# A change to a kernel

A Trainium2 kernel in raw Bass. Each change is traced through the code before it is run; then its result is given, and at the end why.

## The inputs

From the reference program:

~~~python
D_MODEL = 1024
BATCH = 1
SEQ = 1024
DEPTH = 1
PLE_DIM = 256
N_HEADS = 16
N_KV_HEADS = 2
HEAD_DIM = 64
GROUP = N_HEADS // N_KV_HEADS
ATTN_WIDTH = N_HEADS * HEAD_DIM
KV_WIDTH = N_KV_HEADS * HEAD_DIM
CONV_WIDTH = D_MODEL
CONV_KERNEL = 31
WINDOW = 128
BLOCK = 128
ROPE_DIM = HEAD_DIM // 4
ROPE_THETA = 500000.0
N_BRANCH = 2
EPS = 1e-6
MAX_POS_OFFSET = 1024
COL_SIZES = (CONV_WIDTH, CONV_WIDTH, CONV_WIDTH,
             ATTN_WIDTH, KV_WIDTH, KV_WIDTH, ATTN_WIDTH,
             D_MODEL, D_MODEL)
IN_WIDTH = sum(COL_SIZES)
kernel_name = "hybrid_conformer_conv_swa_sink_gated_merge"
_drawn_inputs = setup_inputs
def setup_inputs(seed: int = 0) -> dict:
    key = jax.random.key(seed)
    ks = jax.random.split(key, 20)
    f32 = jnp.float32
    x = jax.random.normal(ks[0], (BATCH, SEQ, D_MODEL), f32)
    p = jax.random.normal(ks[1], (DEPTH, BATCH, SEQ, PLE_DIM), f32)
    offsets = jax.random.randint(ks[2], (BATCH, 1), 0, MAX_POS_OFFSET, dtype=jnp.int32)
    positions = offsets + jnp.arange(SEQ, dtype=jnp.int32)[None, :]
    w_in = jax.random.normal(ks[3], (DEPTH, D_MODEL, IN_WIDTH), f32) * D_MODEL ** -0.5
    ln_pre = 1.0 + 0.05 * jax.random.normal(ks[4], (DEPTH, D_MODEL), f32)
    ln_post = 1.0 + 0.05 * jax.random.normal(ks[5], (DEPTH, D_MODEL), f32)
    w_dw = jax.random.normal(ks[6], (DEPTH, CONV_KERNEL, CONV_WIDTH), f32) * CONV_KERNEL ** -0.5
    b_dw = 0.02 * jax.random.normal(ks[7], (DEPTH, CONV_WIDTH), f32)
    conv_ln_g = 1.0 + 0.05 * jax.random.normal(ks[8], (DEPTH, CONV_WIDTH), f32)
    conv_ln_b = 0.02 * jax.random.normal(ks[9], (DEPTH, CONV_WIDTH), f32)
    w_pw = jax.random.normal(ks[10], (DEPTH, CONV_WIDTH, CONV_WIDTH), f32) * CONV_WIDTH ** -0.5
    sinks = 0.5 * jax.random.normal(ks[11], (DEPTH, N_HEADS), f32)
    w_br_conv = jax.random.normal(ks[12], (DEPTH, CONV_WIDTH, D_MODEL), f32) * CONV_WIDTH ** -0.5
    w_br_attn = jax.random.normal(ks[13], (DEPTH, ATTN_WIDTH, D_MODEL), f32) * ATTN_WIDTH ** -0.5
    w_out = jax.random.normal(ks[14], (DEPTH, D_MODEL, D_MODEL), f32) * D_MODEL ** -0.5
    w_ple_gate = jax.random.normal(ks[15], (DEPTH, D_MODEL, D_MODEL), f32) * D_MODEL ** -0.5
    w_ple_proj = jax.random.normal(ks[16], (DEPTH, PLE_DIM, D_MODEL), f32) * PLE_DIM ** -0.5
    return {"x": x, "p": p, "positions": positions, "w_in": w_in, "ln_pre": ln_pre,
            "ln_post": ln_post, "w_dw": w_dw, "b_dw": b_dw, "conv_ln_g": conv_ln_g,
            "conv_ln_b": conv_ln_b, "w_pw": w_pw, "sinks": sinks, "w_br_conv": w_br_conv,
            "w_br_attn": w_br_attn, "w_out": w_out, "w_ple_gate": w_ple_gate,
            "w_ple_proj": w_ple_proj}
def setup_inputs(seed=0):
    import zlib
    import numpy as np
    out = dict(_drawn_inputs(seed))
    spreads = {}
    factors = {'conv_ln_b': 4.323, 'sinks': 8.0}
    for name, (base, spread) in spreads.items():
        noise = np.random.default_rng([zlib.crc32(name.encode()), seed]).standard_normal(out[name].shape)
        drawn = base * np.exp(spread * noise) if base else spread * noise
        out[name] = __import__('jax').numpy.asarray(drawn.astype(out[name].dtype))
    for name, factor in factors.items():
        out[name] = (out[name] * factor).astype(out[name].dtype)
    return out
~~~

## The kernel

This version passes the check below. Parts that the changes do not touch are left out, as marked.

~~~python
from contextlib import ExitStack
import concourse.bass as bass
from concourse import mybir
F32 = mybir.dt.float32
F32R = mybir.dt.float32r
I32 = mybir.dt.int32
U32 = mybir.dt.uint32
ALU = mybir.AluOpType
ACT = mybir.ActivationFunctionType
AX_X = mybir.AxisListType.X
P = 128
D = 1024
S = 1024
KT = D // P
HALF = 512
PLE_KT = 2
TAPS = 31
PAD = TAPS - 1
HEADS = 16
NB = S // P
HD = 64
# ... lines 22 to 28 left out
Q0 = 34
C0 = 42
D0 = 50
E0 = 58
F0 = 66
G0 = 74
H0 = 82
I0 = 98
TILES = 114
WTILES = 98
PLE_STEPS = 2
COL = {name: 8 * j for j, name in enumerate(("ln_pre", "ln_post", "ln_g", "ln_b", "b_dw"))}
COL_TAPS = 40
COL_INV = COL_TAPS + KT * TAPS
COL_SGN = COL_INV + 1
NCOL = COL_SGN + 1
def build(nc, dram):
    with ExitStack() as ctx:
        def sem(name):
            return ctx.enter_context(nc.semaphore(name))
        KB = 1024
        start = (nc.sbuf_base + 31) // 32 * 32
        RA, RB, RC, RD, RE = (start + 32 * KB * j for j in range(5))
        W = start + 160 * KB
        G = W + 24 * KB
        def at(name, shape, dt, offset):
            return nc.alloc_sbuf_tensor_at(name, [P] + shape, dt, offset=offset)
        h_hi = at("h_hi", [KT, S], F32R, RA)
        h_lo = at("h_lo", [KT, S], F32R, RB)
        ple_out = at("ple_out", [KT, S], F32, RB)
        conv = at("conv", [KT, S], F32, RC)
        qo = at("qo", [KT, S], F32, RD)
# ... lines 61 to 68 stand in the diff
        sin_t = at("sin_t", [S], F32, RE + 16 * KB)
        rtmp = at("rtmp", [S], F32, RE + 20 * KB)
        v_t = at("v_t", [S], F32, RE + 24 * KB)
        k_raw = at("k_raw", [S], F32, RE + 28 * KB)
# ... lines 73 to 77 left out
        o_hi = at("o_hi", [KT, S], F32R, RE)
        o_lo = at("o_lo", [KT, S], F32R, RD)
        merged = at("merged", [KT, S], F32, RA)
        c_hi = at("c_hi", [KT, S], F32R, RB)
        c_lo = at("c_lo", [KT, S], F32R, RC)
# ... lines 83 to 88 left out
        x1_lo = at("x1_lo", [KT, S], F32R, RD)
        result = at("result", [KT, S], F32, RA)
        w_raw = at("w_raw", [2, KT * P], F32, W)
        w_hi = at("w_hi", [2, KT * P], F32R, W + 8 * KB)
# ... lines 93 to 98 stand in the diff
        work = at("work", [S], F32, G + 12 * KB)
        square = at("square", [HALF], F32, G + 14 * KB)
        q_blk = at("q_blk", [KT, P], F32, G + 12 * KB)
        sums = at("sums", [S], F32, G + 16 * KB)
        ident = at("ident", [P], F32, G + 20 * KB)
        ones = at("ones", [P], F32, G + 20 * KB + 512)
        upper = at("upper", [P], F32, G + 21 * KB)
        upper_q = at("upper_q", [P], F32, G + 21 * KB + 512)
        cols = at("cols", [NCOL], F32, G + 22 * KB)
# ... lines 108 to 113 left out
        half_g, half_b, mean_sq, rstd, expo = (names[n] for n in ("half_g", "half_b", "mean_sq", "rstd", "expo"))
        sinks, smax, nmax, esink, denom, rden = (names[n] for n in ("sinks", "smax", "nmax", "esink", "denom", "rden"))
        assert small <= nc.sbuf_usable_end
        psg = ctx.enter_context(nc.psum_tensor("psg", [P, 2, S], F32))
        psb = ctx.enter_context(nc.psum_tensor("psb", [P, 4, HALF], F32))
# ... lines 119 to 123 left out
        w_hi_ready = sem("w_hi_ready")
        w_lo_ready = sem("w_lo_ready")
        tile_done = sem("tile_done")
        ps_free = [sem("ps_free0"), sem("ps_free1")]
        spilled = [sem("spilled0"), sem("spilled1")]
        ple_spilled = [sem(f"ple_spilled{k}") for k in range(KT)]
        gate_loaded = [sem("gate_loaded0"), sem("gate_loaded1")]
        tanh_ready = sem("tanh_ready")
        gated = sem("gated")
        vec = sem("vec")
        pool_own = sem("pool_own")
        sq_made = sem("sq_made")
# ... lines 136 to 143 left out
        var_summed = sem("var_summed")
# ... lines 145 to 148 left out
        bcast_done = sem("bcast_done")
        full_ready = sem("full_ready")
        hi_ready = sem("hi_ready")
        lo_ready = sem("lo_ready")
        conv_done = sem("conv_done")
        csum_done = sem("csum_done")
# ... lines 155 to 158 left out
        mean_done = sem("mean_done")
        centred = sem("centred")
        qk_raw = sem("qk_raw")
        rope_done = sem("rope_done")
# ... lines 163 to 172 left out
        pt_ready = sem("pt_ready")
        pv_done = sem("pv_done")
        o_ready = sem("o_ready")
        ln_scaled = sem("ln_scaled")
        ln_tanh = sem("ln_tanh")
        ln_full = sem("ln_full")
# ... lines 179 to 183 left out
        banks01 = psb[:, 0:2, :].rearrange("p b s -> p (b s)")
        def score_banks(gp):
            return psb[:, 2 * (gp % 2):2 * (gp % 2) + 2, :].rearrange("p b (h k) -> p (b h) k", h=2)
        def col(name, k):
            return cols[:, k + COL[name]:k + COL[name] + 1]
        class Chain:
            def __init__(self, eng, s):
                self.eng, self.s, self.base, self.n = eng, s, 0, 0
            def step(self, ins):
                ins.then_inc(self.s, 1)
                self.n += 1
            def wait(self):
                self.eng.wait_ge(self.s, self.base + self.n)
            def enter(self, i, per, first=0):
                self.before, self.per = self.base + self.n, per
                self.base, self.n = (i - first) * per + self.before, 0
            def leave(self, times):
                assert self.n == self.per, (self.n, self.per)
# ... lines 202 to 207 stand in the diff
            def load_weights(step, slot, need=None):
                if need is not None:
                    sp.wait_ge(w_lo_ready, need)
                sp.dma_start(w_raw[:, slot, :], WALL[:, step, :]).then_inc(w_loaded[slot], 16)
# ... lines 212 to 214 left out
            for k in range(3):
                sp.dma_start(conv[:, k, :], XT[:, k, :]).then_inc(x_loaded[k], 16)
            load_weights(1, 1)
            for k in range(3, KT):
                sp.dma_start(conv[:, k, :], XT[:, k, :]).then_inc(x_loaded[k], 16)
# ... lines 220 to 239 left out
        def _(pe):
# ... lines 241 to 254 left out
            def first_pair():
                order = [(0, 0)] + [(slot, k - slot) for k in range(1, KT - 2) for slot in range(2)]
                order += [(0, KT - 2), (0, KT - 1)] + [(1, k) for k in range(KT - 3, KT)]
                for slot, k in order:
# ... lines 259 to 263 left out
                    for n, (w, r) in enumerate(((w_hi, h_hi), (w_lo, h_hi), (w_hi, h_lo))):
                        for h in range(2):
                            mm = nc.tensor.matmul(psg[:, slot, h * HALF:(h + 1) * HALF], w[:, slot, k * P:(k + 1) * P],
# ... lines 267 to 270 left out
            def tile(a2, j, rhs_hi, rhs_lo, ready=None, halves=(0, 1), beside=None):
                pe.wait_ge(w_lo_ready, a2 * 2 + (j + PLE_STEPS + 1))
                pe.wait_ge(ps_free[j], a2 + 4)
                product(j, rhs_hi, rhs_lo, ready, wslot=j, halves=halves, beside=beside)
            def pairs(first, last, rhs_hi, rhs_lo, ready=None, halves=(0, 1)):
                with pe.Fori(first // 2, last // 2) as i:
                    tile(i, 0, rhs_hi, rhs_lo, ready, halves)
                    tile(i, 1, rhs_hi, rhs_lo, None, halves)
            def norm_pair(first, rhs_hi, rhs_lo, ready, half, n):
# ... lines 280 to 287 left out
                tile(first // 2, 1, rhs_hi, rhs_lo, None, (half,), roots)
            def mean_square(ready, count, blocks=range(NB)):
                pe.wait_ge(ready, count)
                for c in blocks:
# ... lines 292 to 300 stand in the diff
            def p_tile_ready(k):
                pe.wait_ge(p_lo_ready, k + 1)
            pe.wait_ge(init_done, 1)
            for t in range(KT):
                if t % 4 == 0:
                    pe.wait_ge(w_lo_ready, t // 4 + 1)
                if t >= 2:
                    pe.wait_ge(ps_free[t % 2], t // 2)
                product(t % 2, p_hi, p_lo, kts=PLE_KT, wslot=t // 4, wk=(t % 4) * PLE_KT,
                        beside=p_tile_ready if t == 0 else None)
                if t == 4:
                    mean_square(sq_used, KT)
                if t == 5:
# ... lines 314 to 334 stand in the diff
                        pe.wait_ge(qk_ready, n * 2 + (3 if g or not first else 2))
                    for par in range(2):
                        if g == 1:
                            pe.wait_ge(prev_used, n * 4 + (par + 1))
                        elif not first and par == 0:
                            pe.wait_ge(pt_ready, n * 4)
                        elif not first:
                            pe.wait_ge(o_ready, n * 2)
                        for j in range(4):
# ... lines 344 to 346 left out
                            mm = nc.tensor.matmul(psb[:, 2 * par + j // 2, c + (P if first else 0):c + 2 * P],
# ... lines 348 to 350 left out
                def transposes(g):
# ... lines 352 to 356 left out
                    for gp in (2 * g, 2 * g + 1):
                        for j in range(4):
                            mm = nc.tensor.transpose(psb[:, gp % 2, j * P:(j + 1) * P], probs[:, 4 * gp + j, :], ident[:])
# ... lines 360 to 374 left out
            def attention(n, slot, c2, second=False):
                scores, _, _ = block_stages(n)
                _, last_transposes, last_outputs = block_stages(n - 1, second)
                def beside(k):
# ... lines 379 to 388 left out
            scores, _, _ = block_stages(0, True)
# ... lines 390 to 396 left out
            _, last_transposes, last_outputs = block_stages(NB - 1)
            def attention_end(k):
                if k == 2:
                    last_transposes(0)
                elif k == 4:
                    last_outputs(0)
# ... lines 403 to 414 stand in the diff
            pairs(H0, H0 + KT, m_hi, m_lo, 4 * KT, (0,))
            H1, I1 = H0 + KT, I0 + KT
            norm_pair(H1, m_hi, m_lo, None, 1, 3)
# ... lines 418 to 420 left out
            pairs(I1, TILES, x1_hi, x1_lo, 6 * KT, (1,))
        @block.gpsimd
        def _(pool):
# ... lines 424 to 487 stand in the diff
                act.nop(nofuse=True)
            def high(a2, j):
                act.wait_ge(w_loaded[j % 2], (a2 + j // 2) * 16 + 32)
                act.wait_ge(tile_done, a2 * 2 + (j + KT - 1))
                nc.scalar.activation(w_hi[:, j % 2, :], w_raw[:, j % 2, :], ACT.Copy).then_inc(w_hi_ready, 1)
            def product_done(a2, j):
                act.wait_ge(tile_done, a2 * 2 + (j + KT + 1))
            def read_out(a2, j):
                act.wait_ge(ps_free[j], a2 + 5)
            def split_high(dst, k, src, scale=1.0):
                settled()
                nc.scalar.activation(dst[:, k, :], src, ACT.Copy, scale=scale).then_inc(hi_ready, 1)
# ... lines 500 to 578 left out
            nc.scalar.activation(v_t[:], cos_t[:], ACT.Sin, scale=0.5).then_inc(sin_ready, 1)
            with act.Fori(1, KT) as i:
                glu_and_merge(i)
            product_done(K_TILE // 2, 0)
            nc.scalar.activation(k_raw[:], psg[:, 0, :], ACT.Copy).then_inc(qk_raw, 1)
            high(K_TILE // 2, 2)
# ... lines 585 to 595 stand in the diff
            query_pair(0)
            act.wait_ge(rope_done, 1)
            for g in range(2):
                for half in range(2):
                    act.dma_start(kdup[half * HD:(half + 1) * HD, g, :], k_raw[g * HD:(g + 1) * HD, :]).then_inc(k_dup, 16)
# ... lines 601 to 608 stand in the diff
            nc.scalar.activation(kblk[:, :, P:], kdup[:, :, 0:P], ACT.Copy).then_inc(qk_ready, 1)
            query_pair(KT // 2 - 1)
            act.wait_ge(rope_done, 1 + KT)
            nc.scalar.activation(q_blk[:, KT // 2:, :], qo[:, KT // 2:, 0:P], ACT.Copy).then_inc(qk_ready, 1)
            def load_qk(n):
                settled()
                nc.scalar.activation(q_blk[:], qo[:, :, bass.ds(n * P, P)], ACT.Copy).then_inc(qk_ready, 1)
                settled()
                nc.scalar.activation(kblk[:], kdup[:, :, bass.ds(n * P - P, 2 * P)], ACT.Copy).then_inc(qk_ready, 1)
# ... lines 618 to 625 left out
            def attention(n, first, last, c2, slot):
# ... lines 627 to 652 left out
                exps(3)
                product_done(c2, slot)
# ... lines 655 to 664 stand in the diff
                read_out(c2, slot)
                spill(GATES[:, n + KT, :], slot)
            c2 = C0 // 2
# ... lines 668 to 670 left out
            with act.Fori(1, NB // 2 - 1) as i:
                attention(i * 2, False, False, i + c2, 0)
                attention(i * 2 + 1, False, False, i + c2, 1)
            attention(NB - 2, False, False, c2 + NB // 2 - 1, 0)
# ... lines 675 to 709 stand in the diff
                    m = i * 2 + j
                    load_gate(m + KT, j, a2)
                    read_out(a2, j)
                    split_high(y_hi, m, work[:], 0.5)
                    high(a2, j + 2)
            with act.Fori(0, KT // 2) as i:
                a2 = i + G0 // 2
                for j in range(2):
                    m = i * 2 + j
                    load_gate(m + 2 * KT, j, a2)
                    act.wait_ge(full_ready, m + (2 * KT + 1))
                    split_high(m_hi, m, merged[:, m, :], 0.5)
                    high(a2, j + 2)
            def x_back(h, k):
                act.dma_start(ring_h[:, 0, k % 2, :], XT[:, k, h * HALF:(h + 1) * HALF]).then_inc(x_again[k % 2], 16)
            def ple_back(h, m, j):
                act.dma_start(ring_h[:, 1, j, :], PLE[:, m, h * HALF:(h + 1) * HALF]).then_inc(ple_loaded[j], 16)
            for k in range(2):
# ... lines 728 to 743 left out
            def gate_tile(a2, j, m, h, more=True, again=True):
                half = slice(h * HALF, (h + 1) * HALF)
                product_done(a2, j)
                act.wait_ge(gated, m + (h * KT + 1))
                if again:
                    ple_back(*again)
                nc.scalar.activation(tanh_h[:], psg[:, j, half], ACT.Tanh, scale=0.5).then_inc(ps_free[j], 1)
                if more:
                    high(a2, j + 2)
# ... lines 753 to 771 left out
        def _(dve):
            own = Chain(dve, vec)
# ... lines 774 to 797 stand in the diff
                if k == 0:
                    nc.vector.tensor_copy(sums[:], sq[:]).then_inc(sq_used, 1)
# ... lines 800 to 811 stand in the diff
                if k < KT:
                    stt(conv[:, k, :], conv[:, k, :], col("ln_pre", k), banks01, ALU.mult, ALU.mult).then_inc(full_ready, 1)
# ... lines 814 to 819 stand in the diff
            own.step(nc.vector.tensor_scalar(cos_t[:], v_t[:], cols[:, COL_INV:COL_INV + 1], None, ALU.mult))
            own.wait()
            own.step(nc.vector.tensor_scalar(sin_t[:], cos_t[:], 0.15915494309189535, MAGIC, ALU.mult, ALU.add))
            own.wait()
            own.step(nc.vector.tensor_scalar(sin_t[:], sin_t[:], MAGIC, None, ALU.subtract))
            for part in TWO_PI:
                own.wait()
# ... lines 827 to 851 stand in the diff
                dve.wait_ge(trig_ready, 2)
                dve.nop(nofuse=True)
                nc.vector.stream_shuffle(rtmp[:], psg[:, slot, :], swap).then_inc(ps_free[slot], 1)
                dve.wait_ge(ps_free[slot], free)
                own.step(nc.vector.tensor_tensor(rtmp[:], rtmp[:], sin_t[:], ALU.mult))
# ... lines 857 to 873 stand in the diff
                def maxima(gp):
                    hs = slice(4 * gp, 4 * gp + 4)
                    dve.wait_ge(cur_copied, n * 4 + (gp + 1))
                    if first:
                        stt(probs[:, hs, :], heads(upper_q[:], 4), NEG, probs[:, hs, :], ALU.mult, ALU.add).then_inc(prev_used, 1)
# ... lines 879 to 902 left out
                def split_window(g):
                    for gp in (2 * g, 2 * g + 1):
# ... lines 905 to 911 left out
                        own.wait()
                        nc.vector.tensor_tensor(cur, ps, prev, ALU.subtract).then_inc(pt_ready, 1)
# ... lines 914 to 917 left out
                normalise(0)
                split_window(0)
# ... lines 920 to 930 stand in the diff
                own.enter(i, 2 * 16, 1)
# ... lines 932 to 975 stand in the diff
                    m = i * 2 + j
# ... lines 977 to 982 stand in the diff
            own.step(nc.vector.memset(sums[:], 0.0))
            own.wait()
            def add_square(a2, j, m, h):
                half = slice(h * HALF, (h + 1) * HALF)
                dve.wait_ge(ps_free[j], a2 + 5)
                dve.wait_ge(sq_used, m + (h + 1) * KT)
                nc.vector.tensor_tensor(sums[:, half], sums[:, half], square[:], ALU.add).then_inc(sq_used, 1)
            def x1_full(h, k):
                half = slice(h * HALF, (h + 1) * HALF)
                dve.wait_ge(bcast_done, 3 + h)
# ... lines 993 to 1006 left out
            def gate_tile(a2, j, m, h):
                half = slice(h * HALF, (h + 1) * HALF)
                dve.wait_ge(ps_free[j], a2 + 5)
                dve.wait_ge(ple_loaded[j], (a2 - (I0 // 2 - 1)) * 16)
                dve.wait_ge(out_ready, m + (h * KT + 1))
                stt(square[:], tanh_h[:], 1.0, ring_h[:, 1, j, :], ALU.add, ALU.mult).then_inc(gated, 1)
                dve.wait_ge(gated, m + (h * KT + 2))
# ... lines 1014 to 1025 stand in the diff
            dve.sem_inc(out_ready, 1)
            for m in range(KT):
                if m == 0:
# ... lines 1029 to 1038 stand in the diff
           w_pw, sinks, w_br_conv, w_br_attn, w_out, w_ple_gate, w_ple_proj):
    import numpy as np
    import concourse.bacc as bacc
# ... lines 1042 to 1047 left out
    first = np.stack([glu, val, gconv, gattn], axis=2).reshape(P, 4 * KT, KT * P)
# ... lines 1049 to 1052 left out
    taps = np.asarray(w_dw)[0].reshape(TAPS, KT, P).transpose(2, 1, 0).reshape(P, KT * TAPS)
# ... lines 1054 to 1056 left out
    cols = np.concatenate([per_tile(a) for a in (ln_pre, ln_post, conv_ln_g, conv_ln_b, b_dw)] +
# ... lines 1058 to 1078 left out
~~~

## The check

Each version is built for the chip and then run in the instruction-level simulator with its race detector on. The run must end, and the outputs must be finite and agree with the reference within bounds. A version can fail by a data race, a semaphore race, a deadlock, NaN or inf, wrong values, a read of memory that it has not written, or a refusal by the build. The simulator fills memory that was never written with NaN and refuses most reads of bytes that still belong to an earlier tile.

## Change 1, to the kernel above

~~~diff
--- before.py
+++ after.py
@@ -61,8 +61,8 @@
         p_raw = at("p_raw", [PLE_KT, S], F32, RD)
         p_hi = at("p_hi", [PLE_KT, S], F32R, RD + 8 * KB)
         p_lo = at("p_lo", [PLE_KT, S], F32R, RD + 16 * KB)
-        u_off = RD + 24 * KB
-        u = at("u", [PAD + S], F32, u_off)
+        u_size = (4 * (PAD + S) + 31) // 32 * 32
+        u = [at(f"u{j}", [PAD + S], F32, RD + 32 * KB - u_size * (2 - j)) for j in range(2)]
         kdup = at("kdup", [2, S], F32, RE)
         vkeys = at("vkeys", [NB, P], F32, RE + 8 * KB)
         cos_t = at("cos_t", [S], F32, RE + 12 * KB)
@@ -93,6 +93,7 @@
         w_lo = at("w_lo", [2, KT * P], F32R, W + 16 * KB)
         tanh_t = at("tanh_t", [S], F32, G)
         diag = at("diag", [NB, P], F32, G)
+        diag_ln = at("diag_ln", [NB, P], F32, G + 4 * KB)
         tanh_h = at("tanh_h", [HALF], F32, G + 2 * KB)
         ring_h = at("ring_h", [2, 2, HALF], F32, G + 4 * KB)
         ring = at("ring", [2, S], F32, G + 4 * KB)
@@ -202,6 +203,8 @@
                 self.base, self.n = self.before + self.per * times, 0
         def x1_beside(m):
             return range((m - 2) * 3 // 2, min(KT, (m - 1) * 3 // 2)) if m >= 2 else ()
+        def norm_beside(m):
+            return ((0,), (1, 2), (3,), (4, 5), (6,), (7,), (), ())[m]
         block = ctx.enter_context(nc.Block())
         @block.sync
         def _(sp):
@@ -292,9 +295,9 @@
                     mm = nc.tensor.matmul(psb[:, 2, c:c + 1], sums[:, c * P:(c + 1) * P], ones[:, 0:1],
                                           start=True, stop=True)
                 mm.then_inc(msq_done, 1)
-            def broadcast(n, banks=(0, 1)):
+            def broadcast(n, banks=(0, 1), source=diag):
                 pe.wait_ge(diag_ready, n)
-                dg = diag[:].rearrange("p c q -> p (c q)")
+                dg = source[:].rearrange("p c q -> p (c q)")
                 for h, bank in enumerate(banks):
                     mm = nc.tensor.matmul(psb[:, bank, :], ones[:], dg[:, h * HALF:(h + 1) * HALF], start=True, stop=True)
                 mm.then_inc(bcast_done, 1)
@@ -314,21 +317,16 @@
                     broadcast(1)
             first_pair()
             pairs(A0 + 2, Q0, h_hi, h_lo)
-            def conv_mean_and_values(k):
+            def turn_values(k):
                 if k != 1:
                     return
-                pe.wait_ge(csum_done, KT + 1)
-                for h in range(2):
-                    mm = nc.tensor.matmul(psb[:, h, :], ones[:], sums[:, h * HALF:(h + 1) * HALF], start=True, stop=True)
-                mm.then_inc(mean_done, 1)
                 pe.wait_ge(ps_free[1], 4 + V_TILE // 2 + 1)
                 for c in range(NB):
                     mm = nc.tensor.transpose(psb[:, 2 + c // 4, (c % 4) * P:(c % 4 + 1) * P], v_t[:, c * P:(c + 1) * P], ident[:])
                 mm.then_inc(v_turned, 1)
             tile(Q0 // 2, 0, h_hi, h_lo)
-            tile(Q0 // 2, 1, h_hi, h_lo, beside=conv_mean_and_values)
+            tile(Q0 // 2, 1, h_hi, h_lo, beside=turn_values)
             pairs(Q0 + 2, C0, h_hi, h_lo)
-            pe.wait_ge(centred, KT)
             def block_stages(n, first=False):
                 def scores(g):
                     if g == 0 or first:
@@ -403,12 +401,20 @@
                     last_transposes(1)
                 elif k == 6:
                     last_outputs(1)
-                elif k == 7:
-                    pe.wait_ge(o_ready, 2 * NB)
-                    mean_square(var_summed, KT + 1)
+            def conv_mean(k):
+                if k != 1:
+                    return
+                pe.wait_ge(csum_done, KT + 1)
+                pe.wait_ge(pt_ready, 4 * NB)
+                pe.wait_ge(o_ready, 2 * NB)
+                for h in range(2):
+                    mm = nc.tensor.matmul(psb[:, h, :], ones[:], sums[:, h * HALF:(h + 1) * HALF], start=True, stop=True)
+                mm.then_inc(mean_done, 1)
             tile(D0 // 2, 0, h_hi, h_lo, beside=attention_end)
-            tile(D0 // 2, 1, h_hi, h_lo, beside=lambda k: broadcast(2) if k == 4 else None)
-            pairs(D0 + 2, E0, h_hi, h_lo)
+            tile(D0 // 2, 1, h_hi, h_lo, beside=conv_mean)
+            pairs(D0 + 2, D0 + 6, h_hi, h_lo)
+            tile(D0 // 2 + 3, 0, h_hi, h_lo, beside=lambda k: mean_square(var_summed, KT + 1) if k == 1 else None)
+            tile(D0 // 2 + 3, 1, h_hi, h_lo, beside=lambda k: broadcast(2, source=diag_ln) if k == 1 else None)
             pairs(E0, F0, o_hi, o_lo, KT)
             pairs(F0, G0, c_hi, c_lo, 2 * KT)
             pairs(G0, H0, y_hi, y_lo, 3 * KT)
@@ -424,64 +430,22 @@
             own = Chain(pool, pool_own)
             nc.gpsimd.memset(ones[:], 1.0).then_inc(init_done, 1)
             own.step(nc.gpsimd.memset(expo[:], -0.5))
-            def low_part(step, slot):
-                pool.wait_ge(w_hi_ready, step + 1)
-                nc.gpsimd.tensor_tensor(w_lo[:, slot, :], w_raw[:, slot, :], w_hi[:, slot, :].bitcast(F32),
-                                        ALU.subtract).then_inc(w_lo_ready, 1)
-            def low(a2, j):
-                low_part(a2 * 2 + (PLE_STEPS + j), j % 2)
             def rsqrt(n, c=slice(0, NB)):
                 pool.wait_ge(msq_ready, n)
                 own.wait()
                 nc.gpsimd.tensor_tensor(rstd[:, c], mean_sq[:, c], expo[:, c], ALU.pow).then_inc(rstd_ready, 1)
-            def add_conv(i):
-                pool.wait_ge(conv_done, i + 2)
-                pool.wait_ge(csum_done, i + 1)
-                nc.gpsimd.tensor_tensor(sums[:], sums[:], conv[:, i, :], ALU.add).then_inc(csum_done, 1)
-            pool.wait_ge(w_lo_ready, 1)
-            low_part(1, 1)
             rsqrt(1)
             nc.gpsimd.memset(sums[:], 0.0).then_inc(csum_done, 1)
-            for j in range(6):
-                low(0, j)
             pool.wait_ge(sin_ready, 1)
             own.step(nc.gpsimd.tensor_tensor(cos_t[:], v_t[:], v_t[:], ALU.mult))
             own.wait()
             nc.gpsimd.tensor_scalar(cos_t[:], cos_t[:], -2.0, 1.0, ALU.mult, ALU.add).then_inc(trig_ready, 1)
             nc.gpsimd.tensor_scalar(sin_t[:], sin_t[:], cols[:, COL_SGN:COL_SGN + 1], None, ALU.mult).then_inc(trig_ready, 1)
-            with pool.Fori(1, KT) as i:
-                low(i * 2, 2)
-                add_conv(i - 1)
-                low(i * 2, 3)
-                low(i * 2, 4)
-                low(i * 2, 5)
-            low(Q0 // 2, 0)
-            add_conv(KT - 1)
-            low(Q0 // 2, 1)
             pool.wait_ge(mean_done, 1)
             nc.gpsimd.memset(sums[:], 0.0).then_inc(var_summed, 1)
-            pool.wait_ge(spilled[1], 16 * 8)
-            with pool.Fori(0, KT // 2) as i:
-                low(i + Q0 // 2 + 1, 0)
-                low(i + Q0 // 2 + 1, 1)
-                for j in range(2):
-                    c = i * 2 + j
-                    pool.wait_ge(centred, c + 1)
-                    pool.wait_ge(var_summed, c + 1)
-                    nc.gpsimd.tensor_tensor(ring[:, 1, :], conv[:, c, :], conv[:, c, :], ALU.mult).then_inc(sq_made, 1)
-                    pool.wait_ge(sq_made, c + 1)
-                    nc.gpsimd.tensor_tensor(sums[:], sums[:], ring[:, 1, :], ALU.add).then_inc(var_summed, 1)
-            def lows(first, last):
-                with pool.Fori(first // 2, last // 2) as i:
-                    low(i, 0)
-                    low(i, 1)
-            lows(Q0 + 10, D0 + 2)
             rsqrt(2)
-            lows(D0 + 2, H0 + KT + 2)
             rsqrt(3, slice(0, NB // 2))
-            lows(H0 + KT + 2, I0 + 2)
             rsqrt(4, slice(NB // 2, NB))
-            lows(I0 + 2, TILES)
         @block.scalar
         def _(act):
             def settled():
@@ -585,11 +549,11 @@
             product_done(K_TILE // 2, 1)
             act.wait_ge(trig_ready, 1)
             nc.scalar.activation(v_t[:], psg[:, 1, :], ACT.Copy).then_inc(ps_free[1], 1)
-            def query_pair(i):
+            def query_pair(i, conv_over=False):
                 for j in range(2):
                     high(i + Q0 // 2, j + 1)
                     product_done(i + Q0 // 2, j)
-                    if j == 0:
+                    if conv_over:
                         act.wait_ge(conv_done, KT + 1)
                     settled()
                     nc.scalar.activation(qo[:, i * 2 + j, :], psg[:, j, :], ACT.Copy).then_inc(qk_raw, 1)
@@ -601,8 +565,8 @@
             act.wait_ge(v_turned, 1)
             nc.scalar.activation(vkeys[:].rearrange("p c d -> p (c d)"), psb[:, 2:4, :].rearrange("p b s -> p (b s)"),
                                  ACT.Copy).then_inc(v_ready, 1)
-            with act.Fori(1, KT // 2 - 1) as i:
-                query_pair(i)
+            query_pair(1)
+            query_pair(2, True)
             act.wait_ge(rope_done, 1 + KT // 2)
             act.wait_ge(k_dup, 64)
             nc.scalar.activation(q_blk[:, 0:KT // 2, :], qo[:, 0:KT // 2, 0:P], ACT.Copy).then_inc(qk_ready, 1)
@@ -655,10 +619,10 @@
                 if not first:
                     act.wait_ge(ps_free[1 - slot], c2 + 4 + slot)
                 nc.scalar.activation(tanh_t[:], psg[:, slot, :], ACT.Tanh, scale=0.5).then_inc(tanh_ready, 1)
+                high(c2, slot + 2)
                 if not last:
                     load_qk(n + 1)
                 outputs(0)
-                high(c2, slot + 2)
                 outputs(1)
                 if not last:
                     load_v(n + 1)
@@ -675,35 +639,47 @@
             attention(NB - 1, False, True, c2 + NB // 2 - 1, 1)
             act.wait_ge(spilled[0], 16 * 12)
             act.wait_ge(spilled[1], 16 * 12)
-            with act.Fori(0, KT // 2) as i:
-                a2 = i + D0 // 2
-                for j in range(2):
-                    m = i * 2 + j
-                    product_done(a2, j)
-                    act.wait_ge(full_ready, m + KT)
-                    act.wait_ge(bcast_done, 2)
-                    nc.scalar.activation(tanh_t[:], psg[:, j, :], ACT.Tanh, scale=0.5).then_inc(tanh_ready, 1)
-                    high(a2, j + 2)
-                    act.wait_ge(full_ready, m + (KT + 1))
-                    split_high(o_hi, m, qo[:, m, :], 0.5)
-                    act.wait_ge(ln_scaled, m + 1)
-                    act.wait_ge(ln_full, m + 1 if j == 0 else m)
-                    settled()
-                    nc.scalar.activation(ring[:, j, :], conv[:, m, :], ACT.Tanh, bias=half_b[:, bass.ds(m, 1)],
-                                         scale=half_g[:, bass.ds(m, 1)]).then_inc(ln_tanh, 1)
-            act.wait_ge(ln_full, KT + 1)
+            def square_conv(c):
+                act.wait_ge(centred, c + 1)
+                if c >= 2:
+                    act.wait_ge(var_summed, c)
+                nc.scalar.activation(ring[:, c % 2, :], conv[:, c, :], ACT.Square).then_inc(sq_made, 1)
+            for m in range(KT):
+                a2, j = (D0 + m) // 2, m % 2
+                product_done(a2, j)
+                act.wait_ge(full_ready, m + KT)
+                nc.scalar.activation(tanh_t[:], psg[:, j, :], ACT.Tanh, scale=0.5).then_inc(tanh_ready, 1)
+                high(a2, j + 2)
+                act.wait_ge(full_ready, m + (KT + 1))
+                split_high(o_hi, m, qo[:, m, :], 0.5)
+                if m < KT // 2:
+                    square_conv(2 * m)
+                    square_conv(2 * m + 1)
             def load_gate(r, slot, a2):
                 act.wait_ge(ps_free[slot], a2 + 4)
                 act.dma_start(ring[:, slot, :], GATES[:, r, :]).then_inc(gate_loaded[slot], 16)
-            with act.Fori(0, KT // 2) as i:
-                a2 = i + E0 // 2
-                for j in range(2):
-                    m = i * 2 + j
-                    load_gate(m, j, a2)
-                    if j == 0:
-                        act.wait_ge(tile_done, E0 + KT)
-                    split_high(c_hi, m, conv[:, m, :], 0.5)
-                    high(a2, j + 2)
+            def norm_tanh(k):
+                act.wait_ge(ln_scaled, k + 1)
+                if k >= 2:
+                    act.wait_ge(ln_full, k - 1)
+                nc.scalar.activation((tanh_t, work)[k % 2][:], conv[:, k, :], ACT.Tanh, bias=half_b[:, k:k + 1],
+                                     scale=half_g[:, k:k + 1]).then_inc(ln_tanh, 1)
+            def c_high(k):
+                act.wait_ge(ln_full, k + 1)
+                split_high(c_hi, k, conv[:, k, :], 0.5)
+            act.wait_ge(bcast_done, 2)
+            for m in range(KT):
+                a2, j = (E0 + m) // 2, m % 2
+                load_gate(m, j, a2)
+                if m == 0:
+                    act.wait_ge(tile_done, E0 + KT)
+                for k in norm_beside(m):
+                    norm_tanh(k)
+                    if k > 0:
+                        c_high(k - 1)
+                high(a2, j + 2)
+                if m == KT - 1:
+                    c_high(KT - 1)
             with act.Fori(0, KT // 2) as i:
                 a2 = i + F0 // 2
                 for j in range(2):
@@ -774,24 +750,28 @@
             stt = nc.vector.scalar_tensor_tensor
             def product_done(a2, j):
                 dve.wait_ge(tile_done, a2 * 2 + (j + KT + 1))
+            def low(step, slot):
+                dve.wait_ge(w_hi_ready, step + 1)
+                nc.vector.tensor_tensor(w_lo[:, slot, :], w_raw[:, slot, :], w_hi[:, slot, :].bitcast(F32),
+                                        ALU.subtract).then_inc(w_lo_ready, 1)
+            def tile_low(t):
+                low(t + PLE_STEPS, t % 2)
             def split_low(dst, hi, k, src, count, scale=1.0):
                 dve.wait_ge(hi_ready, count)
                 stt(dst[:, k, :], src, scale, hi[:, k, :].bitcast(F32), ALU.mult, ALU.subtract).then_inc(lo_ready, 1)
             def variance(n, c=slice(0, NB)):
                 dve.wait_ge(msq_done, n)
                 nc.vector.tensor_scalar(mean_sq[:, c], psb[:, 2, c], 1.0 / D, EPS, ALU.mult, ALU.add).then_inc(msq_ready, 1)
-            def diagonal(n, c=slice(0, NB)):
+            def diagonal(n, c=slice(0, NB), into=diag):
                 k = c.stop - c.start
                 dve.wait_ge(rstd_ready, n)
-                nc.vector.tensor_tensor(diag[:, 0:k, :], ident[:].rearrange("p (a q) -> p a q", a=1).to_broadcast([P, k, P]),
+                nc.vector.tensor_tensor(into[:, 0:k, :], ident[:].rearrange("p (a q) -> p a q", a=1).to_broadcast([P, k, P]),
                                         rstd[:, c].rearrange("p (c a) -> p c a", a=1).to_broadcast([P, k, P]),
                                         ALU.mult).then_inc(diag_ready, 1)
-            dve.wait_ge(w_hi_ready, 1)
-            nc.vector.tensor_tensor(w_lo[:, 0, :], w_raw[:, 0, :], w_hi[:, 0, :].bitcast(F32), ALU.subtract).then_inc(w_lo_ready, 1)
+            low(0, 0)
             for k in range(PLE_KT):
                 dve.wait_ge(p_hi_ready, k + 1)
                 nc.vector.tensor_tensor(p_lo[:, k, :], p_raw[:, k, :], p_hi[:, k, :].bitcast(F32), ALU.subtract).then_inc(p_lo_ready, 1)
-            nc.vector.memset(u[:, 0:PAD], 0.0).then_inc(conv_done, 1)
             for k in range(KT):
                 dve.wait_ge(sq_ready, k + 1)
                 sq = (tanh_t, work)[k % 2]
@@ -800,12 +780,15 @@
                 else:
                     dve.wait_ge(sq_used, k)
                     nc.vector.tensor_tensor(sums[:], sums[:], sq[:], ALU.add).then_inc(sq_used, 1)
+                if k == 3:
+                    low(1, 1)
             dve.wait_ge(consts_loaded, 16 * 5)
             taps = cols[:, COL_TAPS:COL_TAPS + KT * TAPS]
             own.step(nc.vector.tensor_scalar(taps, taps, 0.5, None, ALU.mult))
             own.step(nc.vector.tensor_scalar(half_g[:], cols[:, COL["ln_g"]:COL["ln_g"] + KT], 0.5, None, ALU.mult))
             own.step(nc.vector.tensor_scalar(half_b[:], cols[:, COL["ln_b"]:COL["ln_b"] + KT], 0.5, None, ALU.mult))
             variance(1)
+            tile_low(0)
             diagonal(1)
             dve.wait_ge(bcast_done, 1)
             for k in range(KT + 1):
@@ -814,6 +797,8 @@
                 if k > 0:
                     dve.wait_ge(ple_spilled[k - 1], 16)
                     split_low(h_lo, h_hi, k - 1, conv[:, k - 1, :], k)
+                if k == 2:
+                    tile_low(1)
             dve.wait_ge(pos_loaded, 16)
             own.step(nc.vector.tensor_copy(v_t[:], k_raw[:].bitcast(I32)))
             own.wait()
@@ -827,25 +812,52 @@
                 own.step(stt(cos_t[:], sin_t[:], -part, cos_t[:], ALU.mult, ALU.add))
             own.wait()
             nc.vector.tensor_scalar(cos_t[:], cos_t[:], 3.1415925, -3.1415925, ALU.min, ALU.max).then_inc(ang_ready, 1)
-            with dve.Fori(0, KT) as i:
-                own.enter(i, TAPS)
+            tile_low(2)
+            dve.wait_ge(tile_done, KT)
+            nc.vector.memset(u[0][:, 0:PAD], 0.0)
+            nc.vector.memset(u[1][:, 0:PAD], 0.0).then_inc(conv_done, 1)
+            def conv_input(i):
                 product_done(i * 2, 1)
                 dve.wait_ge(ps_free[0], i * 2 + 5)
-                dve.wait_ge(conv_done, i + 1)
-                stt(u[:, PAD:], tanh_t[:], 1.0, psg[:, 1, :], ALU.add, ALU.mult).then_inc(ps_free[1], 1)
-                dve.wait_ge(ps_free[1], i * 2 + 5)
-                def tap(j):
-                    return cols[:, bass.ds(i * TAPS + (COL_TAPS + j), 1)]
-                acc = conv[:, i, :]
-                own.step(nc.vector.tensor_scalar(acc, u[:, 0:S], tap(0), cols[:, bass.ds(i + COL["b_dw"], 1)], ALU.mult, ALU.add))
-                own.step(nc.vector.tensor_scalar(work[:], u[:, 1:1 + S], tap(1), None, ALU.mult))
-                for j in range(2, TAPS):
-                    dst = (acc, work[:])[j % 2]
-                    dve.wait_ge(vec, own.base + own.n - 1)
-                    own.step(stt(dst, u[:, j:j + S], tap(j), dst, ALU.mult, ALU.add))
-                own.wait()
-                nc.vector.tensor_tensor(acc, acc, work[:], ALU.add).then_inc(conv_done, 1)
-            own.leave(KT)
+                if i >= 2:
+                    dve.wait_ge(conv_done, i)
+                stt(u[i % 2][:, PAD:], tanh_t[:], 1.0, psg[:, 1, :], ALU.add, ALU.mult).then_inc(ps_free[1], 1)
+            def add_to_mean(i):
+                dve.wait_ge(conv_done, i + 2)
+                dve.wait_ge(csum_done, i + 1)
+                nc.vector.tensor_tensor(sums[:], sums[:], conv[:, i, :], ALU.add).then_inc(csum_done, 1)
+            def conv_steps():
+                for i in range(KT):
+                    def tap(j):
+                        return cols[:, COL_TAPS + i * TAPS + j:COL_TAPS + i * TAPS + j + 1]
+                    acc, src = conv[:, i, :], u[i % 2]
+                    dve.wait_ge(ps_free[1], i * 2 + 5)
+                    own.step(nc.vector.tensor_scalar(acc, src[:, 0:S], tap(0), col("b_dw", i), ALU.mult, ALU.add))
+                    yield
+                    if i > 0:
+                        add_to_mean(i - 1)
+                        yield
+                    dve.wait_ge(conv_done, i + 1)
+                    own.step(nc.vector.tensor_scalar(work[:], src[:, 1:1 + S], tap(1), None, ALU.mult))
+                    yield
+                    for j in range(2, TAPS):
+                        dst = (acc, work[:])[j % 2]
+                        dve.wait_ge(vec, own.base + own.n - 1)
+                        own.step(stt(dst, src[:, j:j + S], tap(j), dst, ALU.mult, ALU.add))
+                        yield
+                    own.wait()
+                    nc.vector.tensor_tensor(acc, acc, work[:], ALU.add).then_inc(conv_done, 1)
+                    yield
+                add_to_mean(KT - 1)
+            steps = conv_steps()
+            def taps(n):
+                for _ in range(n):
+                    next(steps, None)
+            for t in range(2, Q0 - 1):
+                if t % 4 == 2:
+                    conv_input(t // 4)
+                tile_low(t + 1)
+                taps(7 if t % 2 == 0 else 8)
             swap = [p ^ 8 if p < 16 else p for p in range(32)]
             def rope(t, slot, count, free):
                 dve.wait_ge(qk_raw, count)
@@ -857,17 +869,14 @@
                 own.step(nc.vector.tensor_tensor(t, t, cos_t[:], ALU.mult))
                 own.wait()
                 nc.vector.tensor_tensor(t, t, rtmp[:], ALU.add).then_inc(rope_done, 1)
+            tile_low(Q0)
+            taps(4)
             rope(k_raw[:], 0, 1, K_TILE // 2 + 5)
-            with dve.Fori(0, KT // 2) as i:
-                own.enter(i, 4)
-                dve.wait_ge(mean_done, 1)
-                for j in range(2):
-                    c = i * 2 + j
-                    stt(conv[:, c, :], banks01, -1.0 / D, conv[:, c, :], ALU.mult, ALU.add).then_inc(centred, 1)
-                for j in range(2):
-                    dve.wait_ge(rope_done, i * 2 + (j + 1))
-                    rope(qo[:, i * 2 + j, :], j, i * 2 + (j + 2), i + (Q0 // 2 + 5))
-            own.leave(KT // 2)
+            for j in range(KT):
+                tile_low(Q0 + 1 + j)
+                taps(5 if j < 5 else 40)
+                dve.wait_ge(rope_done, j + 1)
+                rope(qo[:, j, :], j % 2, j + 2, (Q0 + j) // 2 + 5)
             def heads(ap, n):
                 return ap.rearrange("p (a q) -> p a q", a=1).to_broadcast([P, n, P])
             def attention(n, first, c2, slot):
@@ -920,11 +929,11 @@
                 normalise(1)
                 dve.wait_ge(tanh_ready, n + 1)
                 dve.wait_ge(spilled[slot], (c2 - C0 // 2) * 16 + 16 * 8)
-                if slot == 1:
-                    dve.wait_ge(var_summed, KT + 1)
                 stt(ring[:, slot, :], tanh_t[:], 1.0, psg[:, slot, :], ALU.add, ALU.mult).then_inc(ps_free[slot], 1)
+                low(c2 * 2 + (slot + 2 + PLE_STEPS), slot)
                 split_window(1)
             c2 = C0 // 2
+            tile_low(C0 + 1)
             attention(0, True, c2, 0)
             attention(1, False, c2, 1)
             with dve.Fori(1, NB // 2) as i:
@@ -932,44 +941,67 @@
                 attention(i * 2, False, i + c2, 0)
                 attention(i * 2 + 1, False, i + c2, 1)
             own.leave(NB // 2 - 1)
+            def centre(c):
+                dve.wait_ge(mean_done, 1)
+                stt(conv[:, c, :], banks01, -1.0 / D, conv[:, c, :], ALU.mult, ALU.add).then_inc(centred, 1)
+            def add_to_variance(c):
+                dve.wait_ge(sq_made, c + 1)
+                dve.wait_ge(var_summed, c + 1)
+                nc.vector.tensor_tensor(sums[:], sums[:], ring[:, c % 2, :], ALU.add).then_inc(var_summed, 1)
             own.wait()
-            dve.sem_inc(ln_full, 1)
-            variance(2)
-            dve.wait_ge(ps_free[1], D0 // 2 + 4)
-            diagonal(2)
-            dve.wait_ge(bcast_done, 2)
-            with dve.Fori(0, KT // 2) as i:
-                own.enter(i, 2)
-                a2 = i + D0 // 2
-                for j in range(2):
-                    m = i * 2 + j
-                    dve.wait_ge(tanh_ready, m + (KT + 1))
-                    stt(work[:], tanh_t[:], 1.0, psg[:, j, :], ALU.add, ALU.mult).then_inc(ps_free[j], 1)
-                    dve.wait_ge(ps_free[j], i + (D0 // 2 + 5))
-                    nc.vector.tensor_tensor(qo[:, m, :], qo[:, m, :], work[:], ALU.mult).then_inc(full_ready, 1)
-                    nc.vector.tensor_tensor(conv[:, m, :], conv[:, m, :], banks01, ALU.mult).then_inc(ln_scaled, 1)
-                    split_low(o_lo, o_hi, m, qo[:, m, :], m + (KT + 1), 0.5)
-                    dve.wait_ge(ln_tanh, m + 1)
-                    own.step(nc.vector.tensor_scalar(conv[:, m, :], conv[:, m, :], cols[:, bass.ds(m + COL["ln_g"], 1)],
-                                                     cols[:, bass.ds(m + COL["ln_b"], 1)], ALU.mult, ALU.add))
-                    own.wait()
-                    stt(conv[:, m, :], ring[:, j, :], 1.0, conv[:, m, :], ALU.add, ALU.mult).then_inc(ln_full, 1)
-            own.leave(KT // 2)
+            for m in range(KT):
+                a2, j = (D0 + m) // 2, m % 2
+                if m == 6:
+                    variance(2)
+                dve.wait_ge(tanh_ready, m + (KT + 1))
+                stt(work[:], tanh_t[:], 1.0, psg[:, j, :], ALU.add, ALU.mult).then_inc(ps_free[j], 1)
+                tile_low(D0 + m + 2)
+                dve.wait_ge(ps_free[j], a2 + 5)
+                nc.vector.tensor_tensor(qo[:, m, :], qo[:, m, :], work[:], ALU.mult).then_inc(full_ready, 1)
+                if m < KT // 2:
+                    centre(2 * m)
+                    centre(2 * m + 1)
+                split_low(o_lo, o_hi, m, qo[:, m, :], m + (KT + 1), 0.5)
+                if m < KT // 2:
+                    add_to_variance(2 * m)
+                    add_to_variance(2 * m + 1)
+                if m == 6:
+                    diagonal(2, into=diag_ln)
+            def norm_scale(k):
+                dve.wait_ge(bcast_done, 2)
+                nc.vector.tensor_tensor(conv[:, k, :], conv[:, k, :], banks01, ALU.mult).then_inc(ln_scaled, 1)
+            def norm_finish(k):
+                dve.wait_ge(ln_tanh, k + 1)
+                own.step(nc.vector.tensor_scalar(conv[:, k, :], conv[:, k, :], col("ln_g", k), col("ln_b", k), ALU.mult, ALU.add))
+                own.wait()
+                stt(conv[:, k, :], (tanh_t, work)[k % 2][:], 1.0, conv[:, k, :], ALU.add, ALU.mult).then_inc(ln_full, 1)
+            def c_low(k):
+                split_low(c_lo, c_hi, k, conv[:, k, :], k + (2 * KT + 1), 0.5)
             def gate(a2, j, r):
                 product_done(a2, j)
                 dve.wait_ge(gate_loaded[j], r * 16)
-            with dve.Fori(0, KT // 2) as i:
-                for j in range(2):
-                    m = i * 2 + j
-                    split_low(c_lo, c_hi, m, conv[:, m, :], m + (2 * KT + 1), 0.5)
-                    gate(i + E0 // 2, j, i + 1)
-                    stt(merged[:, m, :], ring[:, j, :], 1.0, psg[:, j, :], ALU.add, ALU.mult).then_inc(ps_free[j], 1)
+            for m in range(KT):
+                a2, j = (E0 + m) // 2, m % 2
+                for k in norm_beside(m):
+                    norm_scale(k)
+                    if k > 0:
+                        norm_finish(k - 1)
+                    if k > 1:
+                        c_low(k - 2)
+                if m == 6:
+                    norm_finish(KT - 1)
+                    c_low(KT - 2)
+                gate(a2, j, m // 2 + 1)
+                stt(merged[:, m, :], ring[:, j, :], 1.0, psg[:, j, :], ALU.add, ALU.mult).then_inc(ps_free[j], 1)
+                tile_low(E0 + m + 2)
+            c_low(KT - 1)
             with dve.Fori(0, KT // 2) as i:
                 for j in range(2):
                     m = i * 2 + j
                     gate(i + F0 // 2, j, i + 5)
                     dve.wait_ge(lo_ready, m + 3 * KT)
                     nc.vector.tensor_tensor(work[:], psg[:, j, :], ring[:, j, :], ALU.mult).then_inc(ps_free[j], 1)
+                    low(i * 2 + (j + F0 + 2 + PLE_STEPS), j)
                     split_low(y_lo, y_hi, m, work[:], m + (3 * KT + 1), 0.5)
             with dve.Fori(0, KT // 2) as i:
                 for j in range(2):
@@ -977,6 +1009,7 @@
                     gate(i + G0 // 2, j, i + 9)
                     dve.wait_ge(full_ready, m + 2 * KT)
                     stt(work[:], ring[:, j, :], 1.0, psg[:, j, :], ALU.add, ALU.mult).then_inc(ps_free[j], 1)
+                    low(i * 2 + (j + G0 + 2 + PLE_STEPS), j)
                     dve.wait_ge(ps_free[j], i + (G0 // 2 + 5))
                     nc.vector.tensor_tensor(merged[:, m, :], merged[:, m, :], work[:], ALU.add).then_inc(full_ready, 1)
                     split_low(m_lo, m_hi, m, merged[:, m, :], m + (4 * KT + 1), 0.5)
@@ -1014,12 +1047,14 @@
                 stt(result[:, m, half], square[:], 0.5, wout[:, m, half], ALU.mult, ALU.add).then_inc(out_ready, 1)
             with dve.Fori(0, KT // 2) as i:
                 for j in range(2):
+                    low(i * 2 + (j + H0 + 2 + PLE_STEPS), j)
                     add_square(i + H0 // 2, j, i * 2 + j, 0)
             for m in range(KT):
                 if m == 0:
                     variance(3, slice(0, NB // 2))
                     diagonal(3, slice(0, NB // 2))
                 some_x1(0, m)
+                tile_low(H0 + KT + m + 2)
                 add_square((H0 + KT + m) // 2, m % 2, m, 1)
             dve.wait_ge(sq_used, 3 * KT)
             dve.sem_inc(gated, 1)
@@ -1029,10 +1064,12 @@
                     variance(4, slice(NB // 2, NB))
                     diagonal(4, slice(NB // 2, NB))
                 some_x1(1, m)
+                tile_low(I0 + m + 2)
                 gate_tile((I0 + m) // 2, m % 2, m, 0)
-            with dve.Fori(0, KT // 2) as i:
-                for j in range(2):
-                    gate_tile(i + (I0 + KT) // 2, j, i * 2 + j, 1)
+            for m in range(KT):
+                if m < KT - 2:
+                    tile_low(I0 + KT + m + 2)
+                gate_tile((I0 + KT + m) // 2, m % 2, m, 1)
 SHAPES = {"xT": [P, KT, S], "pT": [P, PLE_KT, S], "weights": [P, PLE_STEPS + WTILES, KT * P], "cols": [P, NCOL],
           "masks": [P, 3, P], "positions": [P, S], "sinks_b": [P, HEADS]}
 def kernel(x, p, positions, w_in, ln_pre, ln_post, w_dw, b_dw, conv_ln_g, conv_ln_b,
~~~

### Trace

1. The diff, hunk by hunk:
 - `u` becomes two buffers at the end of RD. `diag_ln` is added at G + 4 KB. `norm_beside` is new.
 - PE: `broadcast` takes a source. The conv mean moves from the Q tiles to the D tiles, and the wait on `centred` goes. Mean square and broadcast 2 move to D0+6 and D0+7.
 - Pool: all `low` parts, the conv sum and the variance sum are removed.
 - ACT: `query_pair` takes `conv_over`, and only pair 2 passes True. `high` moves earlier in attention. The D and E loops are unrolled with `square_conv`, `norm_tanh` and `c_high`.
 - DVE: takes over `low`. `conv_steps` is a generator, interleaved by `taps(n)`. `rope`, centring, variance, norm and gate loops are rewritten. Tail loops gain `low` calls.

2. Placement of `u`. `u_size` = (4·1054+31)//32·32 = 4224. `u[0]` starts at RD+32768−8448 = RD+24320 and `u[1]` at RD+28544, ending at RD+32768. `p_lo` occupies RD+16384..24576, so `u[0]` overlaps its last 256 bytes. Do the memsets meet live `p_lo`? `dve.wait_ge(tile_done, KT)` stands before both memsets. PLE tiles are the first KT products, so their reads are over. That closes.

3. `u` against `qo`. `qo` tile k is at RD+4096k. Tile 5 is RD+20480..24576, tile 6 reaches 28672, and tile 7 reaches 32768. The overlap with `u` is tiles 5, 6 and 7. Tiles 0 to 3 are written by pairs 0 and 1 without a conv wait and touch no byte of `u`. Pair 2 writes tiles 4 and 5 under `act.wait_ge(conv_done, KT + 1)`. Pair 3 follows it on ACT, and that wait already holds. Memory is safe; the wait needs its producer traced.

4. `conv_done` producers: the second memset, `.then_inc(conv_done, 1)`, gives 1. Each conv tile's last `tensor_tensor(acc, acc, work[:], ALU.add).then_inc(conv_done, 1)` gives one more. KT + 1 = 9 is therefore met only when tile 7's final add completes. All of these are on DVE, inside the generator.

5. Count of generator steps. For i = 0: first tap 1, second tap 1, taps j = 2..30 make 29, final add 1, a total of 32. For i = 1..7 one more yield follows `add_to_mean(i - 1)`, giving 33. The final add of tile 7 is issued by call number 32 + 7·33 = 263.

6. Calls made before the query ropes. `for t in range(2, Q0 - 1)` is t = 2..32. Even t: 2,4,..,32 is 16 trips of 7 = 112. Odd t: 3..31 is 15 trips of 8 = 120. The total is 232. Then `taps(4)` makes 236, and `rope(k_raw[:], 0, 1, ...)` waits for `qk_raw` 1, which ACT's `k_raw` copy gives without any conv wait.

7. Does the spreading itself stall earlier? `conv_input(i)` comes after 30·i steps. For i = 2, `conv_done` ≥ 2 needs step 32, and 60 are done. For i = 7, `conv_done` ≥ 7 needs tile 5's end at step 32+5·33 = 197, and 210 are done. Conv i starts at step 33i (i > 0), later than its input at 30i, for example 231 against 210 for i = 7. That part is consistent.

8. Query loop, `for j in range(KT)`: `taps(5 if j < 5 else 40)`, then `rope(qo[:, j, :], j % 2, j + 2, ...)`, whose first line is `dve.wait_ge(qk_raw, count)`.
 - j = 0: 241 steps, rope needs `qk_raw` ≥ 2, given by pair 0 tile 0.
 - j = 1: 246, needs 3, pair 0 tile 1.
 - j = 2: 251, needs 4, pair 1.
 - j = 3: 256, needs 5, pair 1.
 - j = 4: 261, needs 6.
 The sixth `qk_raw` increment is the copy of `qo` tile 4 in `query_pair(2, True)`.

9. Can that increment happen with 261 steps issued? In `query_pair`, with `conv_over`, the order is `high`, `product_done`, `act.wait_ge(conv_done, KT + 1)`, `settled()`, then the activation with `.then_inc(qk_raw, 1)`. ACT therefore waits for 9. Tile 7 occupies steps 231..263. Step 261 is its 31st: 1 first tap, 2 mean add, 3 second tap, and 4..32 are taps j = 2..30, so 31 is j = 29. Tap 30 and the final add are still unissued. `conv_done` stands at 8.

10. Would something else close the gap of two steps? The large call, 40, comes only at j = 5, after rope 4 in DVE program order. The Trainium skill's PSUM page says VectorE's queue is strict FIFO, so rope 4's wait blocks what follows. ACT is likewise in order, and no other instruction shown raises `conv_done` or `qk_raw`: the counts used by `add_to_mean` (i + 2) and by rope (j + 2) agree with 1 + tiles done and 1 + query tiles copied. The step count was retaken from `TAPS = 31`: range(2, 31) has 29 members, so 263 stands. DVE waits for `qk_raw` 6 from ACT, and ACT waits for `conv_done` 9 from DVE.

11. Is the wait perhaps not really reached? Tile 4's matmul needs weights for Q0+4. `tile_low(Q0 + 1 + j)` at j = 4 has issued Q0+5, so both weights of the pair are available, and `ps_free` for the earlier query tiles is raised by ropes 0 to 3, whose shuffles read the banks. The product can complete, and ACT then reaches the conv wait.

12. Remaining places, briefly. `diag_ln` (G+4K..8K) shares bytes with `ring` slot 0, and `diagonal(2)` writes it at m = 6, after `add_to_variance(6)` has read slot 0 at m = 3. `conv_mean` overwrites psb banks 0 and 1 only after `pt_ready` 4·NB and `o_ready` 2·NB. `sums` for the variance is zeroed on Pool after `mean_done`. `ones` and `diag_ln` feed an fp32 matmul like the old `diag`. None of these is met before the stall.

13. Weighing: the circular wait at query tile 4 depends on fixed program counts, not on timing, so it occurs on every schedule. No earlier race or refusal appeared in the printed lines. The forecast is that the run stops with DVE in rope 4 and ACT in `query_pair(2, True)`.

Verdict before the run: it deadlocks (chance of passing: 4 in 100).

### Result

The version deadlocked.

~~~text
DeadlockException: Deadlock detected!
simulate(): machine quiescent with 6 timeline(s) still parked — deadlock:
  Core 0: DVE waits for ACT, ACT waits for DVE.
  The program has branches, so an instruction said to be still to come may never run.
  Core 0: DVE is stuck at I-4567 (EventSemaphore, just before kernel.py:866): qk_raw (Sem163) is 5 and must be >= 6. ACT I-2729 (Activation, kernel.py:559) would add 1, but comes 1 instruction after I-2728, where ACT is stuck; 3 more instructions would add to it.
  Core 0: ACT is stuck at I-2728 (EventSemaphore, just before kernel.py:559): conv_done (Sem153) is 8 and must be >= 9. DVE I-4579 (TensorTensor, kernel.py:849) would add 1, but comes 7 instructions after I-4567, where DVE is stuck.
  Core 0: PE is stuck at I-776 (RegisterAlu, just before kernel.py:253): w_lo_ready (Sem115) is 42 and must be >= 43. DVE I-4575 (TensorTensor, kernel.py:755) would add 1, but comes 5 instructions after I-4567, where DVE is stuck; 51 more instructions would add to it.
  Core 0: SP is stuck at I-5692 (FusedRegOps, just before kernel.py:214): w_lo_ready (Sem115) is 42 and must be >= 43. DVE I-4575 (TensorTensor, kernel.py:755) would add 1, but comes 5 instructions after I-4567, where DVE is stuck; 51 more instructions would add to it.
  Core 0: PL is stuck at I-2482 (Memset, kernel.py:445): mean_done (Sem161) is 0 and must be >= 1. PE I-1419 (Matmult, kernel.py:411) would add 1, but comes 551 instructions after I-776, where PE is stuck.
~~~

## Why change 1 failed

Another version passed the same check. Against the failing version:

~~~diff
--- before.py
+++ after.py
@@ -685,17 +685,17 @@
                 for j in range(2):
                     m = i * 2 + j
                     load_gate(m + KT, j, a2)
+                    high(a2, j + 2)
                     read_out(a2, j)
                     split_high(y_hi, m, work[:], 0.5)
-                    high(a2, j + 2)
             with act.Fori(0, KT // 2) as i:
                 a2 = i + G0 // 2
                 for j in range(2):
                     m = i * 2 + j
                     load_gate(m + 2 * KT, j, a2)
+                    high(a2, j + 2)
                     act.wait_ge(full_ready, m + (2 * KT + 1))
                     split_high(m_hi, m, merged[:, m, :], 0.5)
-                    high(a2, j + 2)
             def x_back(h, k):
                 act.dma_start(ring_h[:, 0, k % 2, :], XT[:, k, h * HALF:(h + 1) * HALF]).then_inc(x_again[k % 2], 16)
             def ple_back(h, m, j):
@@ -874,7 +874,7 @@
             rope(k_raw[:], 0, 1, K_TILE // 2 + 5)
             for j in range(KT):
                 tile_low(Q0 + 1 + j)
-                taps(5 if j < 5 else 40)
+                taps(5 if j < 4 else 40)
                 dve.wait_ge(rope_done, j + 1)
                 rope(qo[:, j, :], j % 2, j + 2, (Q0 + j) // 2 + 5)
             def heads(ap, n):
~~~

The two engines wait on each other. In `query_pair(2, True)` ACT waits for `conv_done` KT + 1 = 9 before copying query tile 4, the copy that raises `qk_raw` to 6. On DVE the conv steps come from a generator of 32 + 7·33 = 263 yields, and only call 263, tile 7's last add, makes `conv_done` 9. Before the query ropes 232 + 4 = 236 calls are made. With `taps(5 if j < 5 else 40)` five more precede each of ropes 0 to 4, so 261 are done when the rope of tile 4 waits for `qk_raw` 6. Calls 262 and 263 stand behind that wait, so `conv_done` stays at 8 and `qk_raw` at 5, as the message says.

The rule is that an engine issues in program order; the PSUM page calls the ScalarE and VectorE queues strict FIFO.

`j < 4` makes the 40-call draw at j = 4: 256 calls, then the rest, before that rope. This cures the cycle. The moved `high` lines do not affect it. In the G loop, though, DVE's `low` precedes the `full_ready` increment that ACT awaits before `high`: a second cycle later on, masked here and likely (not run), which the first hunk removes.

A chip would hang too, since the cycle lies in the program's own waits.

The trace in hindsight. The forecast was right. Steps 8 to 10 decided it: 261 calls made, 263 needed, `conv_done` 8 against 9, `qk_raw` 5 against 6; the message confirms the semaphore values. One detail of step 4 is wrong: the memset that gives the first `conv_done` stands before the generator, not inside it, which changes no count. The result settles step 11's question: ACT does reach the conv wait, and `w_lo_ready` 42 agrees with `tile_low` up to Q0 + 5. That step leaned on the left-out body of `product`; step 12 touched attention lines left out. The trace missed the G-loop cycle: DVE's `low` waits for ACT's `high`, which follows a wait on `full_ready` that DVE raises only after `low`. The passing version does not have it.

To carry over. When work is cut into a generator and interleaved with waits, count the calls made before each wait and compare them with the call that raises the semaphore the other engine needs. When a step moves to another engine's queue, as `low` did here, check each loop for a wait that its producer now follows.
